# A change to a kernel

A Trainium2 kernel in Tile for eight cores. Each change is traced through the code before it is run; then its result is given, and at the end why.

## The inputs

From the reference program:

~~~python
D_MODEL = 1024
BATCH = 1
SEQ = 1024
DEPTH = 1
GRID_W = 64
CTX_LEN = 256
EPS = 1e-6
GLA_HEADS = 4
GLA_DK = 64
GLA_DV = 128
GLA_QK = GLA_HEADS * GLA_DK
GLA_V = GLA_HEADS * GLA_DV
GLA_RANK = 16
GLA_TAU = 16.0
GLA_CHUNK = 64
FNET_GROUPS = 4
FNET_GD = 64
FNET_W = FNET_GROUPS * FNET_GD
RG_HEADS = 4
RG_HD = 64
RG_W = RG_HEADS * RG_HD
RG_C = 8.0
CONV_W = 4
CONV_LEFT = 1
MIX_W = GLA_V + FNET_W + RG_W
D_FF = -(-8 * D_MODEL // (3 * 256)) * 256
OFF_K = GLA_QK
OFF_V = OFF_K + GLA_QK
OFF_DEC = OFF_V + GLA_V
OFF_OG = OFF_DEC + 2 * GLA_RANK
OFF_F = OFF_OG + GLA_V
OFF_RX = OFF_F + FNET_W
OFF_RG = OFF_RX + RG_W
N_IN = OFF_RG + RG_W
IN_SPLITS = (OFF_K, OFF_V, OFF_DEC, OFF_OG, OFF_F, OFF_RX, OFF_RG)
kernel_name = 'hybrid_gla_fnet_rglru_prefix_dit'
_drawn_inputs = setup_float32
def setup_float32(seed: int = 0) -> dict:
    key = jax.random.key(0)
    ks = jax.random.split(key, 26)
    D = D_MODEL
    def nrm(k, shape, s):
        return jax.random.normal(k, shape, jnp.float32) * s
    u = jax.random.uniform(ks[19], (DEPTH, 2, RG_W), jnp.float32, 0.9, 0.999)
    p = u ** (1.0 / RG_C)
    rg_lam = jnp.log(p) - jnp.log1p(-p)
    return {
        'x': nrm(ks[0], (BATCH, SEQ, D), 1.0),
        'c': nrm(ks[1], (BATCH, D), 1.0),
        'ctx': nrm(ks[2], (BATCH, CTX_LEN, D), 1.0),
        'c_ctx': nrm(ks[3], (D,), 1.0),
        'w_ada': nrm(ks[4], (DEPTH, D, 6 * D), D ** -0.5),
        'b_ada': nrm(ks[5], (DEPTH, 6 * D), 0.01),
        'g_pre_mix': 1.0 + nrm(ks[6], (DEPTH, D), 0.05),
        'g_post_mix': 1.0 + nrm(ks[7], (DEPTH, D), 0.05),
        'g_pre_ffn': 1.0 + nrm(ks[8], (DEPTH, D), 0.05),
        'g_post_ffn': 1.0 + nrm(ks[9], (DEPTH, D), 0.05),
        'w_in': nrm(ks[10], (DEPTH, D, N_IN), D ** -0.5),
        'w_dec': nrm(ks[11], (DEPTH, 2, GLA_RANK, GLA_QK), GLA_RANK ** -0.5),
        'b_dec': nrm(ks[12], (DEPTH, 2, GLA_QK), 0.1),
        'g_gla': 1.0 + nrm(ks[13], (DEPTH, GLA_DV), 0.05),
        'w_conv': nrm(ks[14], (DEPTH, CONV_W, RG_W), CONV_W ** -0.5),
        'b_conv': nrm(ks[15], (DEPTH, RG_W), 0.01),
        'w_rg_a': nrm(ks[16], (DEPTH, 2, RG_HEADS, RG_HD, RG_HD), RG_HD ** -0.5),
        'b_rg_a': nrm(ks[17], (DEPTH, 2, RG_W), 0.01),
        'w_rg_x': nrm(ks[18], (DEPTH, 2, RG_HEADS, RG_HD, RG_HD), RG_HD ** -0.5),
        'b_rg_x': nrm(ks[20], (DEPTH, 2, RG_W), 0.01),
        'rg_lam': rg_lam,
        'w_out': nrm(ks[21], (DEPTH, MIX_W, D), MIX_W ** -0.5),
        'w_ffn_gate': nrm(ks[22], (DEPTH, D, D_FF), D ** -0.5),
        'w_ffn_up': nrm(ks[23], (DEPTH, D, D_FF), D ** -0.5),
        'w_ffn_down': nrm(ks[24], (DEPTH, D_FF, D), D_FF ** -0.5),
    }
def setup_float32(seed=0):
    import zlib
    import numpy as np
    out = dict(_drawn_inputs(seed))
    spreads = {}
    factors = {'ctx': 2.971,
     'b_ada': 2.997,
     'b_dec': 6.745,
     'g_gla': 8.0,
     'b_conv': 5.612,
     'b_rg_a': 64.0,
     'b_rg_x': 64.0}
    for name, (base, spread) in spreads.items():
        noise = np.random.default_rng([zlib.crc32(name.encode()), seed]).standard_normal(out[name].shape)
        drawn = base * np.exp(spread * noise) if base else spread * noise
        out[name] = jnp.asarray(drawn.astype(out[name].dtype))
    for name, factor in factors.items():
        out[name] = (out[name] * factor).astype(out[name].dtype)
    return out
def setup_inputs():
    return {k: jnp.asarray(v).astype(jnp.bfloat16) for k, v in setup_float32(0).items()}
~~~

## The kernel

This version passes the check below. Parts that the changes do not touch are left out, as marked.

~~~python
import numpy as np
import ml_dtypes
from concourse import mybir
import concourse.bass as bass
from concourse.libnrt import PhysicalAddress, get_dma_mask_from_physical, logical_to_physical_core_id
DBG = None
BF = mybir.dt.bfloat16
F32 = mybir.dt.float32
U8 = mybir.dt.uint8
AF = mybir.ActivationFunctionType
OP = mybir.AluOpType
AB = ("core_a", "core_b")
GRP = [list(range(8))]
EPS = 1e-6
C_UI, C_UO, C_WI, C_WO, C_ON, C_CS, C_SG, C_N = 0, 130, 260, 388, 516, 644, 708, 772
C_J, C_CD = 0, 128
def input_shard_spec():
    return {
        "w_dec": (None, None, None, AB),
        "b_dec": (None, None, AB),
        "w_conv": (None, None, AB),
        "b_conv": (None, AB),
        "w_rg_a": (None, None, AB, None, None),
        "w_rg_x": (None, None, AB, None, None),
        "b_rg_a": (None, None, AB),
        "b_rg_x": (None, None, AB),
        "rg_lam": (None, None, AB),
    }
def const_tables():
# ... lines 30 to 32 left out
    i = np.arange(128)[None, :]
    lo, hi = (t <= 63) * 1.0, (t >= 64) * 1.0
    a[:, C_UI:C_UI + 128] = -((t <= i) * 1.0 - lo) / 16
    a[:, C_UI + 128:C_UI + 129] = -lo / 16
    a[:, C_UI + 129] = -1 / 16
    a[:, C_UO:C_UO + 128] = -((t >= i) * 1.0 - hi) / 16
    a[:, C_UO + 128:C_UO + 129] = -hi / 16
    a[:, C_UO + 129] = -1 / 16
    a[:, C_WI:C_WI + 128] = -1.0 * (t > i) / 16
# ... lines 42 to 59 left out
    for u in range(4):
        for v in range(u + 1):
            b[:, C_CD + 4 * u + v] = (-hi[:, 0] if v == u else -1) / 16
    b[:, C_J:C_J + 128] = -1 / 16
    d = np.zeros((8, 128, 16, 128))
    p = np.arange(128)[:, None]
    for r in range(8):
        tok = np.concatenate([64 * r + np.arange(64), 64 * (15 - r) + np.arange(64)])[None, :]
        for hf in range(2):
            for tt in range(4):
                s = 128 * tt + p
                s = 1023 - s if hf else s
                ang = 2 * np.pi * ((s * tok) % 1024) / 1024
                d[r, :, hf * 8 + tt * 2] = np.cos(ang) / 32
                d[r, :, hf * 8 + tt * 2 + 1] = -np.sin(ang) / 32
    bf = ml_dtypes.bfloat16
    return a.astype(bf), hm.astype(bf), b.astype(bf), d.reshape(8, 128, 2048).astype(bf)
OFFS = {
    "rA": 110720, "rB": 110976, "rC": 111232, "rows2": 161856, "wg0": 17920, "wg1": 22016, "wg2": 26112, "wg3": 30208,
    "wg4": 34304, "wu0": 38400, "wu1": 42496, "wu2": 46592, "wu3": 50688, "wu4": 54784, "wo0": 87104, "wo1": 89152, "wo2": 91200,
    "wo3": 93248, "wo4": 95296, "wo5": 97344, "wo6": 99392, "wo7": 101440, "idt": 169024, "ct": 83456, "ctd": 110400,
    "ct2": 161024, "dt": 71168, "cst": 171904, "csv": 136384, "ones1": 169280, "wa1": 75264, "xt0": 127360, "xt1": 129408,
    "xt2": 79360, "xt3": 103488, "xt4": 105536, "xt5": 107584, "wi": 8192, "wa2": 0, "xo": 85056, "dn": 111488, "dw": 162112,
    "rgn": 82944, "rgw": 147904, "bn": 109632, "bw": 135616, "wcn": 111744, "mm1": 111872, "ev1": 162368, "lr": 81408,
    "rx": 134528, "rxc": 151232, "am": 123264, "prm1": 162496, "sgm": 111936, "scb": 162624, "tp": 162560, "hT": 58880,
    "junk": 112000, "junk2": 114048, "dg": 144576, "ss0": 116096, "ss1": 116160, "ss2": 116224, "ss3": 116288, "ss4": 116352,
    "ss5": 116416, "g1": 162688, "rc": 162752, "kk": 162816, "kv": 120960, "rgf": 145856, "u": 149696, "th": 75264, "aa": 111744,
    "a2": 131456, "bx": 114816, "hi": 117888, "ho": 127360, "msg": 171200, "y0": 171968, "sp": 148416, "q2": 151808, "k2": 152832,
    "ge": 125312, "fc": 161344, "ym": 162880, "evf": 103488, "ev2": 171776, "evs": 107584, "evy": 164928, "scS": 146880,
    "e3f": 169536, "e3": 153856, "kef": 170304, "ke": 154880, "e1": 155904, "e2": 156928, "exd": 174720, "cd": 174784,
    "qt": 157952, "kt": 158976, "qd": 160000, "sx": 174528, "jx": 166976, "pas": 129408, "prm": 171072, "mm2": 174656,
    "ggh": 174848, "st": 136384, "tg": 138432, "lg": 140480, "og": 142528, "gp": 8192, "gc": 172032, "m2": 171968, "rs": 149696,
    "rb": 145600, "sq": 133504, "yq": 16384, "ln": 131456, "rn": 134528, "yg": 144576, "wg5": 12288, "wu5": 58880, "wg6": 62976,
    "wu6": 67072, "wg7": 75264, "wu7": 79360, "yF": 17408, "yT": 169536, "yR": 170560, "tz": 103488, "jn": 163392, "x1": 0,
    "jz": 164416, "D": 162880, "hf2": 105536, "wg8": 4096, "wu8": 107584, "wg9": 111680, "wu9": 115776, "wg10": 119872,
    "wu10": 123968, "wd0": 128064, "wd1": 130112, "wd2": 132160, "wd3": 134208, "wd4": 136256, "wd5": 138304, "wd6": 140352,
    "wd7": 142400, "wd8": 144448, "wd9": 146496, "wd10": 148544, "wd11": 150592, "wd12": 152640, "wd13": 154688, "wd14": 156736,
    "wd15": 158784, "wd16": 160832, "wd17": 71168, "wd18": 73216, "wd19": 92736, "wd20": 94784, "wd21": 96832, "at": 87104,
    "sl0": 16384, "sl1": 98880, "sl2": 99904, "zt": 4096, "sy": 30720, "jy": 30784, "ob0": 28672, "ob1": 29184, "ob2": 29696,
    "ob3": 30208, "gat0": 12288, "gat1": 16384, "gat2": 20480, "gat3": 24576,
}
class Mem:
    def __init__(self, pool, size):
        self.pool, self.size = pool, size
    def __call__(self, name, shape, dtype, s0, s1):
        n = int(np.prod(shape[1:])) * {BF: 2, F32: 4, U8: 1}[dtype]
        assert OFFS[name] + n <= self.size, name
        return self.pool.tile(shape, dtype, name=name, tag=name, offset=OFFS[name])
def kernel(tc, ins, outs):
    nc = tc.nc
    out = outs[0]
    NB0 = 5
    V, S, G, PE, SP = nc.vector, nc.scalar, nc.gpsimd, nc.tensor, nc.sync
    def act(o, i, f, scale=1.0, bias=0.0, **kw):
        return S.activation(o, i, f, bias=bias, scale=scale, **kw)
    def dbg(name, ap):
        if DBG is not None:
            DBG(nc, name, ap)
    with tc.sbuf_pool(name="sb", bufs=1) as pool, tc.psum_pool(name="pp", bufs=8) as pp:
        T = Mem(pool, 192 * 1024 - 2048)
        def ps(shape, dtype=F32, name="ps"):
            return pp.tile(shape, dtype, name=name, tag="ps")
        def nosync(a, b):
            tc.add_manual_dep(a.ins, b.ins.name, mybir.DependencyInfo(mybir.DependencyClass.NoSync, mybir.DependencyReason.DATA), reason="order")
        def sync(a, b):
            tc.add_manual_dep(a.ins, b.ins.name, mybir.DependencyInfo(mybir.DependencyClass.Sync, mybir.DependencyReason.DATA), reason="paced")
        rA = T("rA", [16, 128], BF, 0, 1)
        rB = T("rB", [2, 128], BF, 0, 1)
        rC = T("rC", [8, 128], BF, 0, 1)
        rows2 = T("rows2", [29, 128], BF, 0, 4.5)
        wgu = [[T(f"w{j}{b}", [128, 8, 256], BF, 0, 7) for b in range(NB0)] for j in "gu"]
        wo = [T(f"wo{k}", [128, 1024], BF, 0, 6) for k in range(8)]
        idt = T("idt", [128, 128], BF, 0, 9)
        ct = T("ct", [128, C_N], BF, 0, 9)
        ctd = T("ctd", [128, 134], BF, 0, 1)
        ct2 = T("ct2", [128, 144], BF, 0, 4.5)
        dt_ = T("dt", [128, 16, 128], BF, 0, 6)
        cst = T("cst", [128, 6], F32, 0, 9)
        csv = T("csv", [128, 9], F32, 0, 2)
        ones1 = T("ones1", [1, 128], BF, 0, 9)
        wa1 = T("wa1", [128, 8, 256], BF, 0, 1)
        xt = [T(f"xt{t}", [128, 1024], BF, 0, 1 + (t < 2)) for t in range(6)]
        wi = T("wi", [128, 8, 608], BF, 0, 3.2)
        wa2 = T("wa2", [128, 8, 512], BF, 0, 4)
        xo = T("xo", [128, 1024], BF, 0, 7)
        dn = T("dn", [97, 2, 64], BF, 0, 1)
        dw = T("dw", [97, 2, 64], BF, 0, 4.5)
        rgn = T("rgn", [64, 2, 2, 64], BF, 0, 1)
        rgw = T("rgw", [64, 2, 2, 64], BF, 0, 4.5)
        bn = T("bn", [1, 3, 2, 64], BF, 0, 1)
        bw = T("bw", [1, 3, 2, 64], BF, 0, 4.5)
        wcn = T("wcn", [5, 64], BF, 0, 1)
        mm1 = T("mm1", [128, 2, 2], F32, 0, 1)
        ev1 = T("ev1", [128, 8, 4], F32, 0, 4.5)
        lr = T("lr", [97, 768], BF, 0, 3.2)
        cnp, hnp, bnp, dnp = const_tables()
        idr = nc.inline_tensor(np.eye(128).astype(ml_dtypes.bfloat16), name="itab")
# ... lines 157 to 171 left out
        def load_slow(o, i, depth=4, behind=None):
            d = SP.dma_start(out=o, in_=i)
            if behind is not None:
                sync(d, behind)
            if len(paced) >= depth:
                sync(d, paced[-depth])
            paced.append(d)
        def load_x(t):
            SP.dma_start(out=xt[2 + t][:], in_=ins["x"][0, bass.ds((hsp * (7 - 2 * t) + t) * 128, 128), :])
        def load_c(t, behind=None):
            load_slow(xt[t][:], ins["ctx"][0, bass.ds((hsp * (1 - 2 * t) + t) * 128, 128), :], behind=behind)
        def load_w(o, n, base, st):
            src = ins["w_in"][0, :, base:base + n] if st == 0 else ins["w_in"][0, :, bass.ds(hsq * st + base, n)]
            load_slow(wi[:, :, o:o + n], src.rearrange("(k p) f -> p k f", p=128))
        ffn_loads = []
        def add_ffn(b):
            for j, n in enumerate(("w_ffn_gate", "w_ffn_up")):
                for q in range(2):
                    ffn_loads.append((wgu[j][b][:, 4 * q:4 * q + 4, :],
                                      ins[n][0, 512 * q:512 * q + 512, 256 * b:256 * b + 256].rearrange("(k p) f -> p k f", p=128)))
        def emit(n, behind=None, depth=4):
            for o, i in ffn_loads[:n]:
                load_slow(o, i, depth, behind)
                behind = None
            del ffn_loads[:n]
        SP.dma_start(out=rB[:], in_=ins["b_ada"][0, bass.ds(psp * 256, 256)].rearrange("(a p) -> a p", p=128))
        SP.dma_start(out=wa1[:], in_=ins["w_ada"][0, :, bass.ds(psp * 256, 256)].rearrange("(k p) f -> p k f", p=128))
        load_x(0)
        SP.dma_start(out=ctd[:], in_=hdr[bass.ds(hsp, 1), :, :].rearrange("a p f -> p (a f)"))
        load_x(1)
        load_x(2)
        load_x(3)
        cm = tc.collective(replica_groups=GRP, shared_outs=[ev1[:]], sems=1)
        cc = cm.__enter__()
        V.memset(cst[:, 0:1], 1.0)
        V.memset(cst[:, 1:2], EPS)
        V.memset(cst[:, 2:3], 1.0 + 2.0 ** -22)
        V.memset(cst[:, 3:4], float(np.log(0.5)))
        V.memset(cst[:, 5:6], float(np.log(0.125)))
        G.memset(dn[64:97, :, :], 0.0)
        V.memset(ones1[:], 1.0)
        V.memset(csv[:], 0.0)
        one_c, eps_c, tiny_c, lnh_c = cst[:, 0:1], cst[:, 1:2], cst[:, 2:3], cst[:, 3:4]
        G.dma_start(out=rA[8:16, :], in_=ins["c_ctx"][:].rearrange("(a p) -> a p", p=128))
        G.dma_start(out=rC[:], in_=ins["g_pre_mix"][0, :].rearrange("(a p) -> a p", p=128))
        G.dma_start(out=wcn[0:4, :], in_=ins["w_conv"][0, :, :])
        G.dma_start(out=wcn[4:5, :], in_=ins["b_conv"][:, :])
        G.dma_start(out=dn[64:80, 0, :], in_=ins["w_dec"][0, 0, :, :])
        G.dma_start(out=dn[80:96, 1, :], in_=ins["w_dec"][0, 1, :, :])
        G.dma_start(out=dn[96:97, :, :], in_=ins["b_dec"][:, :, :])
        G.dma_start(out=rgn[:, 0, :, :], in_=ins["w_rg_a"][0, :, 0, :, :].rearrange("d i o -> i d o"))
        G.dma_start(out=rgn[:, 1, :, :], in_=ins["w_rg_x"][0, :, 0, :, :].rearrange("d i o -> i d o"))
        V.memset(lr[96:97, :], 1.0)
        pm, idn = ctd[:, 0:128], idt[:]
        ET = mybir.EngineType
        with tc.manual_schedule(engines={ET.PE, ET.Activation, ET.DVE, ET.Pool, ET.SP}):
            rx = T("rx", [64, 8, 68], BF, 0, 3.2)
            rxc = T("rxc", [64, 260], BF, 0, 3.2)
            am = T("am", [128, 2, 4, 128], BF, 2, 4.5)
            V.memset(rx[:], 0.0)
            V.memset(rxc[:], 0.0)
            hgp = pgp % 2
            G.tensor_copy(cst[:, 4:5], cst[:, bass.ds(hgp, 1)])
            hdv = pdv % 2
            pick = bass.ds((pdv // 2) * 2 + 1 - hdv, 1)
            V.tensor_copy(csv[:, 8:9], csv[:, pick])
            V.tensor_copy(csv[:, 8:9], csv[:, bass.ds(hdv, 1)])
            def warm(n):
                p = ps([128, 128])
                for _ in range(4 * n):
                    PE.matmul(p[:], idn, idn, start=True, stop=True, skip_group_check=True)
            prA = ps([128, 16], BF)
            PE.transpose(prA[:], rA[:], idn[0:16, 0:16])
            prm1 = T("prm1", [128, 10], F32, 0, 4.5)
            sgm = T("sgm", [128, 16], F32, 0, 1)
            scb = T("scb", [128, 2, 8], BF, 0, 4)
            tp = T("tp", [128, 6], F32, 0, 4.5)
            hT = T("hT", [128, 8, 768], BF, 1, 3.2)
            junk = T("junk", [128, 1024], BF, 1, 1)
            junk2 = T("junk2", [128, 1024], BF, 1, 1)
            dg = T("dg", [64, 5, 128], BF, 1, 3.2)
            sst = [T(f"ss{t}", [128, 2, 2], F32, 1, 1) for t in range(6)]
            sst[4] = sst[3]
            def square_a(t, c=0):
                act(junk[:], xt[t][:], AF.Square, accum_out=sst[t][:, 0, c:c + 1])
            def square_v(t, c=0):
                V.scalar_tensor_tensor(junk2[:], xt[t][:], 1.0, xt[t][:], OP.mult, OP.mult, accum_out=sst[t][:, 0, c:c + 1])
            def scales(t, n=1):
                ss = sst[t]
                act(ss[:, 1, 0:n], ss[:, 0, 0:n], AF.Ln, scale=1.0 / 1024, bias=eps_c)
                act(ss[:, 1, 0:n], ss[:, 1, 0:n], AF.Exp, scale=-0.5)
            def apply(t, c=0, E=V):
                E.tensor_scalar(xt[t][:], xt[t][:], sst[t][:, 1, c:c + 1], None, OP.mult)
            pxs = []
            def xposes(t):
                for k2 in range(4):
                    for q in range(2):
                        PE.transpose(pxs[k2][:, q, t * 128:t * 128 + 128], xt[2 + t][:, (2 * k2 + q) * 128:(2 * k2 + q) * 128 + 128], pm)
            V.tensor_scalar(sgm[:], prA[:], -1.0, 40.0, OP.mult, OP.min)
            act(sgm[:], sgm[:], AF.Exp)
            V.tensor_scalar(sgm[:], sgm[:], 1.0, None, OP.add)
            V.reciprocal(sgm[:], sgm[:])
            V.tensor_tensor(scb[:].rearrange("p a b -> p (a b)"), sgm[:], prA[:], OP.mult)
            warm(5)
            prB = ps([128, 2], BF)
            PE.transpose(prB[:], rB[:], idn[0:2, 0:2])
            V.tensor_copy(prm1[:, 0:2], prB[:])
            pm1 = ps([128, 2, 2])
            for b in range(2):
                for k in range(8):
                    PE.matmul(pm1[:, b, :], wa1[:, k, b * 128:b * 128 + 128], scb[:, :, k], start=(k == 0), stop=(k == 7),
                              skip_group_check=True)
            gate1 = V.tensor_tensor(mm1[:], pm1[:], prm1[:, 0:2].unsqueeze(2).to_broadcast([128, 2, 2]), OP.add)
            inc1 = cc.remote_dma_broadcast_einops(ev1[:], mm1[:].rearrange("p a b -> p (a b)"), remote_sem=cc.sems[0], repeat="R p f -> S p R f")
            G.dma_start(out=bn[:, 0, :, :], in_=ins["b_rg_a"][:, :, :])
            G.dma_start(out=bn[:, 1, :, :], in_=ins["b_rg_x"][:, :, :])
            G.dma_start(out=bn[:, 2, :, :], in_=ins["rg_lam"][:, :, :])
            load_c(0, behind=gate1)
            load_c(1)
# ... lines 291 to 296 left out
            load_w(544, 64, 1568, 64)
            load_slow(ct[:], cdr[:, :])
            load_slow(ct2[:], bdr[:, :])
            load_w(256, 128, 1056, 128)
            for q in range(2):
                load_slow(dt_[:, 8 * q:8 * q + 8, :].rearrange("p a b -> p (a b)"),
                          ddr[bass.ds(psp, 1), :, 1024 * q:1024 * q + 1024].rearrange("a p f -> p (a f)"))
            for q in range(2):
                load_slow(wa2[:, 4 * q:4 * q + 4, :],
                          ins["w_ada"][0, 512 * q:512 * q + 512, bass.ds(psp * 512 + 2048, 512)].rearrange("(k p) f -> p k f", p=128))
            load_slow(xo[0:64, :], ins["x"][0, bass.ds(psp * 64, 64), :])
            load_slow(xo[64:128, :], ins["x"][0, bass.ds(960 - psp * 64, 64), :])
            for k in (0, 1, 2, 3, 6, 7):
                load_slow(wo[k][:], ins["w_out"][0, 128 * k:128 * k + 128, :])
            for b in range(NB0):
                add_ffn(b)
            emit(5)
            prC = ps([128, 8], BF)
            PE.transpose(prC[:], rC[:], idn[0:8, 0:8])
            V.tensor_copy(prm1[:, 2:10], prC[:])
            warm(6)
            ptp = ps([128, 6])
            for d in range(2):
                PE.matmul(ptp[64 * d:64 * d + 64, :], wcn[:], ctd[0:5, 128:134], start=True, stop=True, skip_group_check=True)
            square_a(2)
            scales(2)
            square_v(3)
            apply(2)
            pxs += [ps([128, 2, 512], BF) for _ in range(4)]
            xposes(0)
            square_a(4, 1)
            scales(3, 2)
            square_v(5)
            V.tensor_copy(tp[:], ptp[:])
            apply(3)
            xposes(1)
            apply(4, 1)
            xposes(2)
            scales(5)
            apply(5)
            xposes(3)
            square_a(0)
            scales(0)
            cc.wait_inc(cc.sems[0], inc1, acquire=[ev1[:]])
            cm.__exit__(None, None, None)
            mod1 = ev1[:].rearrange("p r (b c) -> p (r b) c", c=2)
            g1 = T("g1", [128, 8, 2], F32, 1, 4.5)
            V.tensor_scalar(g1[:], mod1[:, 8:16, :], 1.0, None, OP.add)
            V.tensor_tensor(g1[:], g1[:], prm1[:, 2:10].unsqueeze(2).to_broadcast([128, 8, 2]), OP.mult)
            for d in range(2):
                sel = bass.ds(hgp, 1) if d == 0 else bass.ds(1 - hgp, 1)
                G.tensor_copy(bw[:, :, d:d + 1, :], bn[:, :, sel, :])
            for d in range(2):
                sel = bass.ds(hgp, 1) if d == 0 else bass.ds(1 - hgp, 1)
                G.tensor_copy(rgw[:, :, d:d + 1, :], rgn[:, :, sel, :])
                G.tensor_scalar(dw[64:97, d:d + 1, :], dn[64:97, sel, :], -1.0, None, OP.mult)
            G.dma_start(out=rows2[0:8, :], in_=ins["g_pre_ffn"][0, :].rearrange("(a p) -> a p", p=128))
            G.dma_start(out=rows2[8:9, :], in_=ins["g_gla"][:, :])
            G.dma_start(out=rows2[9:13, :], in_=ins["b_ada"][0, bass.ds(pgp * 512 + 2048, 512)].rearrange("(a p) -> a p", p=128))
            G.dma_start(out=rows2[13:21, :], in_=ins["g_post_mix"][0, :].rearrange("(a p) -> a p", p=128))
            G.dma_start(out=rows2[21:29, :], in_=ins["g_post_ffn"][0, :].rearrange("(a p) -> a p", p=128))
            def evac(on_act, k, px, lo, c):
                if on_act:
                    act(hT[:, k, lo[0]:lo[1]], px, AF.Identity, scale=g1[:, k, c:c + 1], bias=mod1[:, k, c:c + 1])
                else:
                    V.tensor_scalar(hT[:, k, lo[0]:lo[1]], px, g1[:, k, c:c + 1], mod1[:, k, c:c + 1], OP.mult, OP.add)
            pcs = {}
            def cposes(k2):
                pcs[k2] = ps([128, 2, 256], BF)
                for q in range(2):
                    for t in range(2):
                        PE.transpose(pcs[k2][:, q, t * 128:t * 128 + 128], xt[t][:, (2 * k2 + q) * 128:(2 * k2 + q) * 128 + 128], pm)
            def cevac(k2, on_act):
                for q in range(2):
                    evac(on_act, 2 * k2 + q, pcs[k2][:, q, :], (0, 256), 1)
            def proj(o, m, lo, n, p=None, ks=range(8)):
                p = ps([128, n]) if p is None else p
                for k in ks:
                    PE.matmul(p[0:m, :], wi[:, k, o:o + m], hT[:, k, lo:lo + n], start=(k == 0), stop=(k == 7))
                return p
            def proj_kv(p, t, ks=range(8)):
                for k in ks:
                    PE.matmul(p[:, t % 2, :], hT[:, k, t * 128:t * 128 + 128], wi[:, k, 64:256], start=(k == 0), stop=(k == 7),
                              skip_group_check=True)
            for k2 in range(4):
                for q in range(2):
                    evac(k2 % 2, 2 * k2 + q, pxs[k2][:, q, :], (256, 768), 0)
            pb = ps([128, 3])
            for j in range(3):
                PE.matmul(pb[:, j:j + 1], bw[:, j, :, :].rearrange("p a b -> p (a b)"), ones1[:, 0:1], start=True, stop=True,
                          skip_group_check=True)
            rc = T("rc", [128, 3], F32, 1, 4.5)
            kk = T("kk", [128, 4], F32, 1, 4.5)
            kv = T("kv", [128, 6, 192], BF, 2, 4.5)
            rgf = T("rgf", [128, 512], BF, 2, 4.5)
            u = T("u", [128, 768], BF, 2, 3.2)
            th = T("th", [128, 2, 768], F32, 2, 3.2)
            aa = T("aa", [128, 768], F32, 2, 4.5)
            a2 = T("a2", [128, 768], F32, 2, 3.2)
            bx = T("bx", [128, 768], F32, 2, 4.5)
            hi = T("hi", [64, 768], F32, 2, 4.5)
            ho = T("ho", [64, 512], F32, 3, 4.5)
            msg = T("msg", [64, 129], F32, 3, 4.5)
            y0 = T("y0", [128, 640], F32, 3, 3.2)
            sp = T("sp", [128, 640], BF, 3, 4.5)
            po = proj(384, 96, 256, 512)
            pqk = ps([128, 512], name="pqk")
            proj(0, 128, 256, 512, pqk, range(2))
            act(rx[:, :, 2:66], po[0:64, :].rearrange("p (a b) -> p a b", b=64), AF.Copy)
            apply(0)
            V.tensor_copy(rc[:], pb[:])
            V.tensor_scalar(kk[:, 2:3], rc[:, 2:3], -1.0, None, OP.mult)
            V.tensor_scalar(kk[:, 0:1], kk[:, 2:3], 40.0, None, OP.min)
            square_v(1)
            for o in range(5):
                V.tensor_scalar(dg[:, o, :].rearrange("p (a b) -> p a b", b=64), idn[0:64, 0:64].unsqueeze(1).to_broadcast([64, 2, 64]),
                                tp[0:64, o:o + 1], None, OP.mult)
            scales(1)
            apply(1)
            act(kk[:, 0:1], kk[:, 0:1], AF.Exp)
            act(kk[:, 0:1], kk[:, 0:1], AF.Ln, bias=one_c)
            S.preload_act_table_set("exp_and_others")
            V.tensor_copy(lr[64:96, 256:768], po[64:96, :])
            pu = ps([128, 512])
            for o in range(5):
                PE.matmul(pu[:], dg[:, o, :], rx[0:64, :, o:o + 64], start=(o == 0), stop=(o == 4))
            V.tensor_tensor(kk[:, 0:1], kk[:, 0:1], kk[:, 2:3], OP.max)
            V.tensor_scalar(kk[:, 2:3], kk[:, 0:1], -4.0, None, OP.mult)
            V.tensor_scalar(rc[:, 0:2], rc[:, 0:2], 0.5, None, OP.mult)
            V.tensor_scalar(u[:, 256:768], pu[:], tp[:, 5:6], None, OP.add)
            pl = ps([128, 4, 128])
            plf = pl[:].rearrange("p a b -> p (a b)")
            for t in range(2, 6):
                PE.matmul(pl[:, t - 2, :], lr[64:97, t * 128:t * 128 + 128], dw[64:97, :, :].rearrange("p a b -> p (a b)"),
                          start=True, stop=True, skip_group_check=True)
            cposes(0)
            cposes(1)
            cposes(2)
            cevac(0, True)
            cevac(1, False)
            def gates(lo, n):
                for j in range(2):
                    p = ps([128, n])
                    PE.matmul(p[:], rgw[:, j, :, :].rearrange("p a b -> p (a b)"), u[0:64, lo:lo + n], start=True, stop=True)
                    act(th[:, j, lo:lo + n], p[:], AF.Tanh, scale=0.5, bias=rc[:, j:j + 1])
            def decays(lo, n):
                act(aa[:, lo:lo + n], th[:, 0, lo:lo + n], AF.Exp, scale=kk[:, 2:3], bias=kk[:, 2:3])
# ... lines 444 to 516 left out
            G.tensor_tensor(bx[:, 256:768], a2[:, 256:768], th[:, 1, 256:768], OP.mult)
            def mm(o, l, r, start=True, stop=True):
                PE.matmul(o, l, r, start=start, stop=stop, skip_group_check=True)
            WI, WO, J = ct[:, C_WI:C_WI + 128], ct[:, C_WO:C_WO + 128], ct2[:, C_J:C_J + 128]
# ... lines 521 to 618 left out
            tg = T("tg", [64, 512], F32, 3, 4.5)
            cc.wait_inc(cc.sems[2], incs, acquire=[evs[:]])
            lg = T("lg", [128, 512], F32, 3, 4.5)
            og = T("og", [128, 512], F32, 3, 4.5)
# ... lines 623 to 649 left out
            V.scalar_tensor_tensor(tg[:], tg[:], 1.0, rg, OP.add, OP.mult)
            cc.wait_inc(cc.sems[1], inc2, acquire=[ev2[:]])
            e2v = ev2[:].rearrange("p r b -> p (r b)")
            G.tensor_scalar(sx[:, 16:17], sx[:, 16:17], 1.0 / 1024, EPS, OP.mult, OP.add)
# ... lines 654 to 662 left out
            def fourier(gs):
                for g in gs:
                    for cs in range(2):
                        for n in range(8):
                            PE.matmul(py[64 * cs:64 * cs + 64, g, :], evf5[:, g, n // 4, n % 4, :], dt_[:, 2 * n + cs, :],
                                      start=(n == 0), stop=(n == 7), skip_group_check=True)
            cc.wait_inc(cc.sems[0], incf, acquire=[evf[:]])
            fourier(range(1))
            pss = ps([128, 512])
# ... lines 672 to 680 left out
            V.tensor_tensor(ym[:, :, 0:64], yg[:].rearrange("p (a b) -> p a b", b=64), rn[:].rearrange("p (a b) -> p a b", b=64), OP.mult)
            incy = cc.remote_dma_broadcast_einops(evy[:], ym[:], remote_sem=cc.sems[3], rearrange="R p S f -> S p R f")
            for b in range(NB0, NB0 + 3):
                for j in range(2):
                    wgu[j].append(T(f"w{'gu'[j]}{b}", [128, 8, 256], BF, 3.3, 7))
                add_ffn(b)
            emit(99, behind=yga)
            yF = T("yF", [128, 2, 128], BF, 3.6, 6)
            def rows_pe(j):
                pr = [ps([128, 512]) for n in range(2)]
                for k in range(8):
                    PE.matmul(pr[k // 4][:, 128 * (k % 4):128 * (k % 4) + 128], gc[:, j, k:k + 1].to_broadcast([128, 128]), idn,
                              start=True, stop=True, skip_group_check=True)
                return pr
            def rows_act(j, pr):
                for n, p in enumerate(pr):
                    act(gp[:, j, n * 512:n * 512 + 512], p[:], AF.Copy)
            fourier(range(1, 4))
            act(yq[:], py[:], AF.Copy)
            rows0 = rows_pe(0)
            pyf = ps([128, 2, 128])
            for hh in range(2):
                PE.matmul(pyf[64 * hh:64 * hh + 64, :, :], ct[:, C_SG:C_SG + 64], yq[:, hh::2, :], start=True, stop=True, skip_group_check=True)
            act(yF[:], pyf[:], AF.Copy)
            rows1 = rows_pe(1)
            wparts = ((0, 256), (256, 576), (576, 896), (896, 1024))
            pz = [ps([128, n]) for n in (256, 320, 320, 128)]
            for k in range(2):
                for n, (lo, hi_) in enumerate(wparts):
                    PE.matmul(pz[n][:], yF[:, k, :], wo[4 + k][:, lo:hi_], start=(k == 0), stop=False)
            rows_act(0, rows0)
            rows_act(1, rows1)
            cc.wait_inc(cc.sems[3], incy, acquire=[evy[:]])
            cm.__exit__(None, None, None)
            yT = T("yT", [128, 4, 128], BF, 5, 6)
            yR = T("yR", [128, 2, 128], BF, 5, 6)
            both = evy[:].rearrange("p (h c) f -> p h c f", c=2)
            V.tensor_copy(yT[:, :, 0:64], both[:, :, 0, 0:64])
            V.tensor_copy(yT[:, :, 64:128], both[:, :, 1, 63::-1])
            for o in range(2):
                V.tensor_copy(yR[64 * o:64 * o + 64, :, 0:64], both[0:64, o::2, 0, 64:128])
                V.tensor_copy(yR[64 * o:64 * o + 64, :, 64:128], both[0:64, o::2, 1, 127:63:-1])
            blocks = [(yT[:, h, :], wo[h]) for h in range(4)] + [(yR[:, h, :], wo[6 + h]) for h in range(2)]
            tz = T("tz", [128, 1024], BF, 6, 7)
            jn = T("jn", [128, 1, 512], BF, 6, 6)
            r1, r2, r12 = sx[:, 21:22], sx[:, 22:23], sx[:, 23:24]
            x1 = T("x1", [128, 1024], F32, 6, 9)
            jz = T("jz", [128, 1024], BF, 6, 6)
            D = T("D", [128, 2, 128], BF, 6, 7)
            hf2 = T("hf2", [128, 8, 128], BF, 6, 7)
            def sqz(n):
                c = slice(*wparts[n])
                act(jx[:, c], tz[:, c], AF.Square, accum_out=sx[:, 12 + n:13 + n])
            for n, (lo, hi_) in enumerate(wparts):
                p = pz[n]
                for i, (l, w) in enumerate(blocks):
                    PE.matmul(p[:], l, w[:, lo:hi_], start=False, stop=(i == len(blocks) - 1))
                act(jn[:, 0, 0:hi_ - lo], p[:], AF.Square, accum_out=sx[:, n:n + 1])
                if n == 3:
                    act(sx[:, 6:7], sx[:, 3:4], AF.Ln, scale=1.0 / 1024, bias=sx[:, 5:6])
                    act(r1, sx[:, 6:7], AF.Exp, scale=-0.5)
                    sqz(2)
                if n == 2:
                    sqz(1)
                V.tensor_tensor(tz[:, lo:hi_], p[:], gp[:, 0, lo:hi_], OP.mult)
                V.scalar_tensor_tensor(jz[:, lo:hi_], tz[:, lo:hi_], 1.0, xo[:, lo:hi_], OP.mult, OP.mult, accum_out=sx[:, 8 + n:9 + n])
                if n == 0:
                    V.scalar_tensor_tensor(jz[:, lo:hi_], tz[:, lo:hi_], 1.0, tz[:, lo:hi_], OP.mult, OP.mult, accum_out=sx[:, 12:13])
                if n == 1:
                    G.tensor_tensor(sx[:, 4:5], sx[:, 0:1], sx[:, 1:2], OP.add)
                    G.tensor_scalar(sx[:, 5:6], sx[:, 4:5], 1.0 / 1024, EPS, OP.mult, OP.add)
                if n == 2:
                    G.tensor_scalar(sx[:, 5:6], sx[:, 2:3], 1.0 / 1024, sx[:, 5:6], OP.mult, OP.add)
                    G.tensor_tensor(sx[:, 8:9], sx[:, 8:9], sx[:, 9:10], OP.add)
                    G.tensor_tensor(sx[:, 12:13], sx[:, 12:13], sx[:, 13:14], OP.add)
                    G.tensor_tensor(sx[:, 8:9], sx[:, 8:9], sx[:, 10:11], OP.add)
                if n == 3:
                    G.tensor_tensor(sx[:, 12:13], sx[:, 12:13], sx[:, 14:15], OP.add)
            sqz(3)
            V.tensor_scalar(sx[:, 11:12], sx[:, 11:12], sx[:, 8:9], 2.0, OP.add, OP.mult)
            V.tensor_scalar(sx[:, 17:18], sx[:, 15:16], sx[:, 12:13], r1, OP.add, OP.mult)
            V.tensor_scalar(sx[:, 18:19], sx[:, 17:18], sx[:, 11:12], r1, OP.add, OP.mult)
            act(sx[:, 19:20], sx[:, 18:19], AF.Ln, scale=1.0 / 1024, bias=sx[:, 16:17])
            act(r2, sx[:, 19:20], AF.Exp, scale=-0.5)
            act(D[:, 0, :], idn, AF.Copy, scale=r2)
            V.tensor_scalar(D[:, 1, :], idn, r2, r1, OP.mult, OP.mult)
            warm(9)
            for q in range(4):
                pt = ps([128, 2, 128])
                for i, src in enumerate((xo, tz)):
                    for k in range(2):
                        kk_ = 2 * q + k
                        PE.matmul(pt[:, k, :], src[:, kk_ * 128:kk_ * 128 + 128], D[:, i, :], start=(i == 0 and k == 0), stop=(i == 1),
                                  skip_group_check=True)
                for k in range(2):
                    kk_ = 2 * q + k
                    if q % 2 == 0:
                        act(hf2[:, kk_, :], pt[:, k, :], AF.Identity, scale=m2[:, kk_:kk_ + 1], bias=e2v[:, 8 + kk_:9 + kk_])
                    else:
                        V.tensor_scalar(hf2[:, kk_, :], pt[:, k, :], m2[:, kk_:kk_ + 1], e2v[:, 8 + kk_:9 + kk_], OP.mult, OP.add)
            for n in range(2):
                c = slice(n * 512, n * 512 + 512)
                V.scalar_tensor_tensor(x1[:, c], tz[:, c], r1, xo[:, c], OP.mult, OP.add)
            dbg("x1", x1[:])
            S.preload_act_table_set("silu_and_others")
            for b in range(NB0 + 3, 11):
# ... lines 787 to 791 left out
            for k in range(22):
                load_slow(wd[k][:], ins["w_ffn_down"][0, 128 * k:128 * k + 128, :], 6)
            at = T("at", [128, 22, 128], BF, 7, 8)
            sl = [T(f"sl{i}", [128, 2, 128], F32, 7, 7) for i in range(3)]
            for b in range(11):
                pgu = ps([128, 2, 2, 128])
                for s, j, k in ([(s, j, k) for k in (0, 2, 1, 3, 4, 6, 5, 7) for s in range(2) for j in range(2)] if b == 0 else
                                [(s, j, k) for s in range(2) for j in range(2) for k in range(8)]):
                    PE.matmul(pgu[:, j, s, :], wgu[j][b][:, k, s * 128:s * 128 + 128], hf2[:, k, :],
                              start=((s, j, k) == (0, 0, 0) if b == 0 else k == 0), stop=(k == 7), skip_group_check=True)
                act(sl[b % 3][:], pgu[:, 0, :, :], AF.Silu)
# ... lines 803 to 810 left out
            KL = 19
# ... lines 812 to 828 left out
            NP = 4
            W = 1024 // NP
# ... lines 831 to 865 left out
~~~

## The check

Each version is built for the chip and then run in the instruction-level simulator with its race detector on. The run must end, and the outputs must be finite and agree with the reference within bounds. A version can fail by a data race, a semaphore race, a deadlock, NaN or inf, wrong values, a read of memory that it has not written, or a refusal by the build. The simulator fills memory that was never written with NaN and refuses most reads of bytes that still belong to an earlier tile. Tile gives a tile its slot at its first write; tiles of one tag take their slots in the order in which the code first writes them, while other ready work may be reordered; a deadlock over slots is found when the kernel is built.

## Change 1, to the kernel above

~~~diff
--- before.py
+++ after.py
@@ -75,23 +75,23 @@
     bf = ml_dtypes.bfloat16
     return a.astype(bf), hm.astype(bf), b.astype(bf), d.reshape(8, 128, 2048).astype(bf)
 OFFS = {
-    "rA": 110720, "rB": 110976, "rC": 111232, "rows2": 161856, "wg0": 17920, "wg1": 22016, "wg2": 26112, "wg3": 30208,
+    "rA": 110720, "rB": 110976, "rC": 111232, "rows2": 170048, "wg0": 17920, "wg1": 22016, "wg2": 26112, "wg3": 30208,
     "wg4": 34304, "wu0": 38400, "wu1": 42496, "wu2": 46592, "wu3": 50688, "wu4": 54784, "wo0": 87104, "wo1": 89152, "wo2": 91200,
     "wo3": 93248, "wo4": 95296, "wo5": 97344, "wo6": 99392, "wo7": 101440, "idt": 169024, "ct": 83456, "ctd": 110400,
-    "ct2": 161024, "dt": 71168, "cst": 171904, "csv": 136384, "ones1": 169280, "wa1": 75264, "xt0": 127360, "xt1": 129408,
-    "xt2": 79360, "xt3": 103488, "xt4": 105536, "xt5": 107584, "wi": 8192, "wa2": 0, "xo": 85056, "dn": 111488, "dw": 162112,
-    "rgn": 82944, "rgw": 147904, "bn": 109632, "bw": 135616, "wcn": 111744, "mm1": 111872, "ev1": 162368, "lr": 81408,
-    "rx": 134528, "rxc": 151232, "am": 123264, "prm1": 162496, "sgm": 111936, "scb": 162624, "tp": 162560, "hT": 58880,
-    "junk": 112000, "junk2": 114048, "dg": 144576, "ss0": 116096, "ss1": 116160, "ss2": 116224, "ss3": 116288, "ss4": 116352,
-    "ss5": 116416, "g1": 162688, "rc": 162752, "kk": 162816, "kv": 120960, "rgf": 145856, "u": 149696, "th": 75264, "aa": 111744,
-    "a2": 131456, "bx": 114816, "hi": 117888, "ho": 127360, "msg": 171200, "y0": 171968, "sp": 148416, "q2": 151808, "k2": 152832,
-    "ge": 125312, "fc": 161344, "ym": 162880, "evf": 103488, "ev2": 171776, "evs": 107584, "evy": 164928, "scS": 146880,
-    "e3f": 169536, "e3": 153856, "kef": 170304, "ke": 154880, "e1": 155904, "e2": 156928, "exd": 174720, "cd": 174784,
-    "qt": 157952, "kt": 158976, "qd": 160000, "sx": 174528, "jx": 166976, "pas": 129408, "prm": 171072, "mm2": 174656,
-    "ggh": 174848, "st": 136384, "tg": 138432, "lg": 140480, "og": 142528, "gp": 8192, "gc": 172032, "m2": 171968, "rs": 149696,
-    "rb": 145600, "sq": 133504, "yq": 16384, "ln": 131456, "rn": 134528, "yg": 144576, "wg5": 12288, "wu5": 58880, "wg6": 62976,
-    "wu6": 67072, "wg7": 75264, "wu7": 79360, "yF": 17408, "yT": 169536, "yR": 170560, "tz": 103488, "jn": 163392, "x1": 0,
-    "jz": 164416, "D": 162880, "hf2": 105536, "wg8": 4096, "wu8": 107584, "wg9": 111680, "wu9": 115776, "wg10": 119872,
+    "ct2": 162560, "dt": 71168, "cst": 172928, "csv": 137920, "ones1": 169280, "wa1": 75264, "xt0": 127360, "xt1": 129408,
+    "xt2": 79360, "xt3": 103488, "xt4": 105536, "xt5": 107584, "wi": 8192, "wa2": 0, "xo": 85056, "dn": 111488, "dw": 170304,
+    "rgn": 82944, "rgw": 149440, "bn": 109632, "bw": 135616, "wcn": 111744, "mm1": 111872, "ev1": 172992, "lr": 81408,
+    "rx": 134528, "rxc": 152768, "am": 123264, "prm1": 175808, "sgm": 111936, "scb": 175936, "tp": 175872, "hT": 58880,
+    "junk": 112000, "pmr": 136384, "junk2": 114048, "dg": 146112, "ss0": 116096, "ss1": 116160, "ss2": 116224, "ss3": 116288,
+    "ss4": 116352, "ss5": 116416, "g1": 176000, "rc": 176064, "kk": 176128, "kv": 120960, "rgf": 147392, "u": 151232, "th": 75264,
+    "aa": 111744, "a2": 131456, "bx": 114816, "hi": 117888, "ho": 127360, "msg": 172224, "y0": 173120, "sp": 149952, "q2": 153344,
+    "k2": 154368, "ge": 125312, "fc": 169536, "ym": 162880, "evf": 103488, "ev2": 172800, "evs": 107584, "evy": 164928,
+    "scS": 148416, "e3f": 170560, "e3": 155392, "kef": 171328, "ke": 156416, "e1": 157440, "e2": 158464, "exd": 176256,
+    "cd": 176320, "qt": 159488, "kt": 160512, "qd": 161536, "sx": 175680, "jx": 166976, "pas": 129408, "prm": 172096,
+    "mm2": 176192, "ggh": 176384, "st": 137920, "tg": 139968, "lg": 142016, "og": 144064, "gp": 8192, "gc": 173184, "m2": 173120,
+    "rs": 146112, "rb": 137408, "sq": 133504, "yq": 16384, "ln": 131456, "rn": 134528, "yg": 136384, "wg5": 12288, "wu5": 58880,
+    "wg6": 62976, "wu6": 67072, "wg7": 75264, "wu7": 79360, "yF": 17408, "yT": 169536, "yR": 170560, "tz": 103488, "jn": 163392,
+    "x1": 0, "jz": 164416, "D": 162880, "hf2": 105536, "wg8": 4096, "wu8": 107584, "wg9": 111680, "wu9": 115776, "wg10": 119872,
     "wu10": 123968, "wd0": 128064, "wd1": 130112, "wd2": 132160, "wd3": 134208, "wd4": 136256, "wd5": 138304, "wd6": 140352,
     "wd7": 142400, "wd8": 144448, "wd9": 146496, "wd10": 148544, "wd11": 150592, "wd12": 152640, "wd13": 154688, "wd14": 156736,
     "wd15": 158784, "wd16": 160832, "wd17": 71168, "wd18": 73216, "wd19": 92736, "wd20": 94784, "wd21": 96832, "at": 87104,
@@ -248,6 +248,7 @@
             tp = T("tp", [128, 6], F32, 0, 4.5)
             hT = T("hT", [128, 8, 768], BF, 1, 3.2)
             junk = T("junk", [128, 1024], BF, 1, 1)
+            pmr = T("pmr", [128, 6, 128], BF, 1, 3.2)
             junk2 = T("junk2", [128, 1024], BF, 1, 1)
             dg = T("dg", [64, 5, 128], BF, 1, 3.2)
             sst = [T(f"ss{t}", [128, 2, 2], F32, 1, 1) for t in range(6)]
@@ -261,12 +262,13 @@
                 act(ss[:, 1, 0:n], ss[:, 0, 0:n], AF.Ln, scale=1.0 / 1024, bias=eps_c)
                 act(ss[:, 1, 0:n], ss[:, 1, 0:n], AF.Exp, scale=-0.5)
             def apply(t, c=0, E=V):
-                E.tensor_scalar(xt[t][:], xt[t][:], sst[t][:, 1, c:c + 1], None, OP.mult)
+                E.tensor_scalar(pmr[:, t, :], pm, sst[t][:, 1, c:c + 1], None, OP.mult)
             pxs = []
             def xposes(t):
                 for k2 in range(4):
                     for q in range(2):
-                        PE.transpose(pxs[k2][:, q, t * 128:t * 128 + 128], xt[2 + t][:, (2 * k2 + q) * 128:(2 * k2 + q) * 128 + 128], pm)
+                        PE.matmul(pxs[2 * k2 + q][:, t * 128:t * 128 + 128], xt[2 + t][:, (2 * k2 + q) * 128:(2 * k2 + q) * 128 + 128], pmr[:, 2 + t, :],
+                                  start=True, stop=True, skip_group_check=True)
             V.tensor_scalar(sgm[:], prA[:], -1.0, 40.0, OP.mult, OP.min)
             act(sgm[:], sgm[:], AF.Exp)
             V.tensor_scalar(sgm[:], sgm[:], 1.0, None, OP.add)
@@ -322,7 +324,7 @@
             scales(2)
             square_v(3)
             apply(2)
-            pxs += [ps([128, 2, 512], BF) for _ in range(4)]
+            pxs += [ps([128, 512]) for _ in range(8)]
             xposes(0)
             square_a(4, 1)
             scales(3, 2)
@@ -362,10 +364,11 @@
                     V.tensor_scalar(hT[:, k, lo[0]:lo[1]], px, g1[:, k, c:c + 1], mod1[:, k, c:c + 1], OP.mult, OP.add)
             pcs = {}
             def cposes(k2):
-                pcs[k2] = ps([128, 2, 256], BF)
+                pcs[k2] = ps([128, 2, 256])
                 for q in range(2):
                     for t in range(2):
-                        PE.transpose(pcs[k2][:, q, t * 128:t * 128 + 128], xt[t][:, (2 * k2 + q) * 128:(2 * k2 + q) * 128 + 128], pm)
+                        PE.matmul(pcs[k2][:, q, t * 128:t * 128 + 128], xt[t][:, (2 * k2 + q) * 128:(2 * k2 + q) * 128 + 128], pmr[:, t, :],
+                                  start=True, stop=True, skip_group_check=True)
             def cevac(k2, on_act):
                 for q in range(2):
                     evac(on_act, 2 * k2 + q, pcs[k2][:, q, :], (0, 256), 1)
@@ -380,7 +383,7 @@
                               skip_group_check=True)
             for k2 in range(4):
                 for q in range(2):
-                    evac(k2 % 2, 2 * k2 + q, pxs[k2][:, q, :], (256, 768), 0)
+                    evac(k2 % 2, 2 * k2 + q, pxs[2 * k2 + q][:], (256, 768), 0)
             pb = ps([128, 3])
             for j in range(3):
                 PE.matmul(pb[:, j:j + 1], bw[:, j, :, :].rearrange("p a b -> p (a b)"), ones1[:, 0:1], start=True, stop=True,
@@ -737,9 +740,9 @@
                     PE.matmul(p[:], l, w[:, lo:hi_], start=False, stop=(i == len(blocks) - 1))
                 act(jn[:, 0, 0:hi_ - lo], p[:], AF.Square, accum_out=sx[:, n:n + 1])
                 if n == 3:
+                    sqz(2)
                     act(sx[:, 6:7], sx[:, 3:4], AF.Ln, scale=1.0 / 1024, bias=sx[:, 5:6])
                     act(r1, sx[:, 6:7], AF.Exp, scale=-0.5)
-                    sqz(2)
                 if n == 2:
                     sqz(1)
                 V.tensor_tensor(tz[:, lo:hi_], p[:], gp[:, 0, lo:hi_], OP.mult)
~~~

### Trace

1. Hunks in order.
 a. `OFFS`: many byte offsets move, mostly by +1536; `"pmr": 136384` is new; the small tiles (`ev1`, `prm1`, `tp`, `g1`, `rc`, `kk`) go above 172928; `yg`, `rb` and `rs` change region.
 b. A new tile `pmr` of [128, 6, 128] BF.
 c. `apply` writes `pmr[:, t, :]` from `pm` instead of scaling `xt[t]` in place; `xposes` becomes a matmul against `pmr[:, 2 + t, :]`.
 d. `pxs` goes from four BF tiles of [128, 2, 512] to eight F32 tiles of [128, 512], tag "ps", `bufs=8`.
 e. `cposes` uses F32 [128, 2, 256] and matmuls.
 f. The first evac reads `pxs[2 * k2 + q][:]`.
 g. `sqz(2)` moves ahead of the Ln and Exp for n == 3.

2. Space around `pmr`. It takes 6·128·2 = 1536 bytes, 136384 to 137920. Below it, `bw` is 135616 + 3·2·64·2 = 136384, so the two touch without overlap. Above it, `csv` and `st` begin at 137920. `st`, `tg`, `lg` and `og` follow at 137920, 139968, 142016 and 144064. For `tg`, `lg` and `og` the printed size is 2048, so `og` ends at 146112, where `dg` begins. `dg` 1280 gives 147392 = `rgf`; `rgf` 1024 gives 148416 = `scS`; `rgw` 149440 + 512 = 149952 = `sp`; `sp` + 1280 = 151232 = `u`; `u` + 1536 = 152768 = `rxc`, which ends at 153288, below `q2` at 153344. The chain from `q2` to `qd` keeps its old spacing, and `qd` at 161536, with the old room of 1024 that `ct2` gave it, ends at 162560, the new `ct2`. `ct2` takes 288 bytes to 162848, under `ym` at 162880.

3. The upper region. `fc` 169536 has room for 512, as before, up to `rows2` 170048, which takes 256 to `dw` 170304, which takes 256 to `e3f` 170560. `e3f`, `kef`, `prm` and `msg` keep their old spacing; `msg` 172224 + 516 = 172740. `ev2` at 172800 has 128 bytes to `cst` 172928, then 24 bytes; `ev1` at 172992 takes 8·4·4 = 128 to 173120, where `y0` starts; `y0` 2560 ends at 175680 = `sx`, which has 128 bytes before `prm1`. `ggh` is at 176384, far below the asserted 194560. `yT` and `yR` did not move (169536 to 171072) and now lie over `fc`, `rows2`, `dw` and part of `e3f`. `dw` is read by the `pl` matmuls and the others feed the phase before the final normalization, while `yT` is written only after `evy` arrives. Nothing printed reads `rows2` or `dw` after that.

4. Do `yg`, `rb` and `rs` collide in time with something? `yg` takes the place of `pmr`, 136384 to 137408 if it is 512 BF; the printed rearrange of `yg` gives no dtype. `rb` has 512 bytes up to `st`. `rs` at 146112 lies over dead `dg` and possibly `rgf`. The shapes of these three and the last reads of `rs` and `rb` stand in left-out lines, so the printed code shows no overlap of live tiles and the point cannot be carried further. `pmr` itself is last read in `cposes`, and `yg` is written after the recurrent phase, so those two do not meet.

5. Remote targets. `ev1` and `ev2` move, at the same offset on all cores. Bytes 172992 to 173120 and 172800 to 172928 have no other printed owner before them, so a peer writing early cannot damage a local tile.

6. Arithmetic of the new matmul. A matmul gives `lhsT.T @ rhs`: out[f, j] = Σ_tok xt[tok, f]·pm[tok, j]·s[tok]. The old path gave (s·xt).T @ pm. They are the same sum. Scale indices: `apply(2)`, `apply(3)`, `apply(4, 1)`, `apply(5)`, `apply(0)` and `apply(1)` fill all six slices; `sst[4] = sst[3]` with c=1 holds for tile 4. `xposes(0)` reads slice 2 after `apply(2)`, `xposes(3)` slice 5 after `apply(5)`; `cposes(0)` reads slices 0 and 1 after `apply(1)`. Every slice is written before it is read. Rounding moves from each product to s in bf16, about 2^-9 relative per token, with the sum in fp32; of the size of the old error.

7. Does anything rely on `xt` having been scaled? The squares read `xt` before its `apply` in both versions. `xposes` and `cposes` are the only printed later readers, and both use `pmr`. `cposes(3)` is not printed but the function covers it.

8. Operand rules. `tensor_scalar` takes a bf16 SBUF input, a [128, 1] fp32 scalar and a bf16 SBUF output. The matmul takes bf16 SBUF operands with fp32 PSUM out. [128, 512] F32 is exactly 2048 bytes, one bank; `cposes` uses 2·256·4 = 2048, one bank also.

9. Start flags. `xposes` writes four 128-column blocks in one bank, each `start=True, stop=True`. The Trainium skill states that the first flag clears bits over the bank, not data, so blocks t=0 to 2 keep their values when t=3 runs, and nothing accumulates afterwards. Is an evac racing a write? Evac of `pxs[j]` reads all 512 columns and therefore depends on all four.

10. Slots: are eight `pxs` tiles more than the pool can give? The first writes run prA, warm, prB, pm1, prC, warm, ptp, then `pxs[0]` to `pxs[7]` inside `xposes(0)`. The last `pxs` tile must take the bank of `ptp`, or otherwise wait for it. `ptp` is read by `V.tensor_copy(tp[:], ptp[:])`, which stands after `xposes(0)` in the text. Vector order there: `square_v(3)`, `apply(2)`, `square_v(5)`, the copy, `apply(3)`. `square_v(5)` needs only the load of `xt[5]` and junk2; the copy needs only the earlier PE matmuls. PE blocked at `pxs[7]` waits for Vector, and Vector reaches the copy without any `xposes` result. No cycle arises, given that each engine keeps its own order.

11. Next tile: `pb` needs a free bank while all eight `pxs` are full. PE has nothing between `xposes(3)` and `pb`. The evacs need `g1` and `mod1`, from `ev1`, `prC` and mm1, all produced by PE before `xposes(0)`. They drain without PE, so `pb`, `po`, `pqk` and on get banks. `pb`, `po`, `pqk`, `pu`, `pl` and three `pcs` make eight, the same count as earlier.

12. Evac shape: `pxs[2*k2+q]` [128, 512] into `hT[:, k, 256:768]`, k = 2·k2 + q: first tile 0, middle 3, last 7. The producer uses the same index.

13. `sqz(2)`: reads `tz[:, 576:896]`, written by Vector at n=2, and writes `sx[:, 14:15]`. Ln reads columns 3 and 5. The GpSimd add of column 14 comes later in the text in both versions. Only ACT order changes, with no wait added towards a later instruction.

14. Weighing. No printed line yields a fault. The riskiest new access is the write of the eighth `pxs` bank while `ptp` is unread; it closes because `V.tensor_copy(tp[:], ptp[:])` depends on nothing from `xposes`. What remains is the unseen lifetimes of `rs` and `rb`, and the coarser scale. The forecast is a pass.

Verdict before the run: it passes the check (chance of passing: 86 in 100).

### Result

The version passed the check.

## Why change 1 passed

A near version was refused by the build:

~~~text
AssertionError: matmul output must be fp32 out.dtype=bfloat16
~~~

From that version to this one (the hunks that bear on the fault; one other is left out):

~~~diff
--- before.py
+++ after.py
@@ -255,5 +268,5 @@
                 for k2 in range(4):
                     for q in range(2):
-                        PE.matmul(pxs[k2][:, q, t * 128:t * 128 + 128], xt[2 + t][:, (2 * k2 + q) * 128:(2 * k2 + q) * 128 + 128], pmr[:, 2 + t, :],
+                        PE.matmul(pxs[2 * k2 + q][:, t * 128:t * 128 + 128], xt[2 + t][:, (2 * k2 + q) * 128:(2 * k2 + q) * 128 + 128], pmr[:, 2 + t, :],
                                   start=True, stop=True, skip_group_check=True)
             V.tensor_scalar(sgm[:], prA[:], -1.0, 40.0, OP.mult, OP.min)
@@ -312,5 +325,5 @@
             square_v(3)
             apply(2)
-            pxs += [ps([128, 2, 512], BF) for _ in range(4)]
+            pxs += [ps([128, 512]) for _ in range(8)]
             xposes(0)
             square_a(4, 1)
@@ -352,5 +365,5 @@
             pcs = {}
             def cposes(k2):
-                pcs[k2] = ps([128, 2, 256], BF)
+                pcs[k2] = ps([128, 2, 256])
                 for q in range(2):
                     for t in range(2):
@@ -371,5 +384,5 @@
             for k2 in range(4):
                 for q in range(2):
-                    evac(k2 % 2, 2 * k2 + q, pxs[k2][:, q, :], (256, 768), 0)
+                    evac(k2 % 2, 2 * k2 + q, pxs[2 * k2 + q][:], (256, 768), 0)
             pb = ps([128, 3])
             for j in range(3):
~~~

The change replaces `PE.transpose` with a real `PE.matmul` whose moving operand is `pmr`, a copy of `pm` scaled per token. The place most likely to break was the PSUM tile receiving it. The transposes could leave bf16 there; a matmul may not. The near version kept `pxs += [ps([128, 2, 512], BF) for _ in range(4)]` and `pcs[k2] = ps([128, 2, 256], BF)` under the new matmuls. The build stopped with "matmul output must be fp32 out.dtype=bfloat16", likely at the first matmul of `xposes(0)`, since the message names no tile.

The message states the rule. The Trainium skill's PSUM page agrees: on trn2 matmul output is fp32, and only transposes write the input dtype.

Here `pxs += [ps([128, 512]) for _ in range(8)]` and `pcs[k2] = ps([128, 2, 256])` take the default F32. Each tile is 2048 bytes per partition, one bank, so eight `pxs` tiles are needed, and writer and reader both index `pxs[2 * k2 + q]`.

These eight fill the pool. The eighth needs a bank that `V.tensor_copy(tp[:], ptp[:])` frees, and that copy waits on nothing from `xposes`. `pb` then gets a bank once an evac has drained one, and evacs need no later PE work.

The trace in hindsight. The forecast was right. Step 8 decided it, with fp32 output of one bank per tile; steps 10 and 11 close the bank supply. Step 11 is false in "all produced by PE before `xposes(0)`": only `prC` is a PE output. `mm1` is written by `V.tensor_tensor` from `pm1`, and `ev1` is filled by the remote broadcast; the PE work behind them does precede `xposes(0)`, so the conclusion stands. Step 4 rested on left-out lines for `rs`, `rb` and `yg`, and step 7 on an unprinted `cposes(3)`. The simulator pass settles that those moves met no reported overlap and that rounding the scale into `pmr` stays within bounds.

To carry over. When a PE transpose is replaced by a matmul with a scaled permutation, check that every PSUM tile it writes becomes fp32, then recount the banks and the indices of writer and reader, and what frees the last bank.
